# A change to a kernel

A Trainium2 kernel in raw Bass. Each change is traced through the code before it is run; then its result is given, and at the end why.

## The inputs

From the reference program:

~~~python
D_MODEL = 1024
BATCH = 1
SEQ = 512
DEPTH = 2
CHUNK = 64
D_MIX = D_MODEL
HEAD_DIM = 64
N_Q_HEADS = 8
N_KV_HEADS = 2
GQA_GROUP = N_Q_HEADS // N_KV_HEADS
D_ATTN = N_Q_HEADS * HEAD_DIM
D_KV = N_KV_HEADS * HEAD_DIM
WINDOW = 128
WINDOW_CHUNKS = WINDOW // CHUNK
ROPE_THETA = 10000.0
D_LRU = D_MIX - D_ATTN
LRU_BLOCKS = 8
LRU_BLOCK_DIM = D_LRU // LRU_BLOCKS
LRU_CONV_WIDTH = 4
LRU_C = 8.0
D_IN_PROJ = D_ATTN + 2 * D_KV + 2 * D_LRU
D_FF = 3 * D_MODEL
FFN_CONV_WIDTH = 3
N_MOD = 6
NORM_EPS = 1e-6
MASK_VALUE = -1e30
kernel_name = "hybrid_swa_sink_rglru_convffn_sandwich_adaln"
~~~

The reference program's inputs, by name, type and shape:

~~~text
x: float32 [1, 512, 1024]
c: float32 [1, 1024]
positions: int32 [1, 512]
ada_w: float32 [2, 1024, 6144]
ada_b: float32 [2, 6144]
mix_pre_g: float32 [2, 1024]
mix_post_g: float32 [2, 1024]
w_in: float32 [2, 1024, 1792]
attn_sinks: float32 [2, 8]
lru_conv_w: float32 [2, 4, 512]
lru_conv_b: float32 [2, 512]
lru_w_a: float32 [2, 8, 64, 64]
lru_b_a: float32 [2, 512]
lru_w_x: float32 [2, 8, 64, 64]
lru_b_x: float32 [2, 512]
lru_lambda: float32 [2, 512]
grp_g_attn: float32 [2, 512]
grp_g_lru: float32 [2, 512]
w_out: float32 [2, 1024, 1024]
ffn_pre_g: float32 [2, 1024]
ffn_post_g: float32 [2, 1024]
ffn_w_up: float32 [2, 1024, 6144]
ffn_conv_w: float32 [2, 3, 6144]
ffn_conv_b: float32 [2, 6144]
ffn_w_down: float32 [2, 3072, 1024]
~~~

## The kernel

This version passes the check below. Parts that the changes do not touch are left out, as marked.

~~~python
import numpy as np
import concourse.bass as bass
from concourse import mybir
from contextlib import ExitStack
P = 128
DEPTH, SEQ, D = 2, 512, 1024
CHUNK, HD, NQ, NKV = 64, 64, 8, 2
D_ATTN, D_LRU = 512, 512
DFF = 3072
EPS = 1e-6
MASK = -1e30
THETA = 10000.0
KT = D // P
AT, LT = D_ATTN // P, D_LRU // P
# ... lines 15 to 18 left out
NPROJ = len(PROJ)
NOUT = KT
GSTEP = 3 * KT
NCH = NPROJ + NOUT + GROUPS * GSTEP
# ... lines 23 to 26 left out
COLS = {}
# ... lines 28 to 57 left out
GRP = 6
SLOTS_W = 6
PE_SHIFT = (1, 3, 5, 7)
SLAB = GRP * P
HALF = SEQ // 2
BACK = 2
def build(nc, A):
# ... lines 65 to 67 left out
    with ctx:
        top = [(nc.sbuf_base + 31) // 32 * 32]
        def at(name, shape, offset, dt=fp32):
# ... lines 71 to 81 left out
        mH = sb("mH", [P, KT, SEQ], fp32r)
        mL = sb("mL", [P, KT, SEQ], fp32r)
        y = sb("y", [P, KT * SEQ])
        I = sb("I", [P, 4, SEQ])
# ... lines 86 to 90 left out
        hH = sb("hH", [P, KT, SEQ], fp32r)
        hL = sb("hL", [P, KT, SEQ], fp32r)
# ... lines 93 to 104 left out
        R = sb("R", [P, 4, SEQ])
        kd = sb("kd", [P, CHUNK + SEQ])
# ... lines 107 to 121 left out
        ps = ctx.enter_context(nc.psum_tensor("ps", [P, 8 * SEQ], fp32))
        def bank(b, n=1):
            return ps[:, b * SEQ:(b + n) * SEQ]
        def xt(j):
            return x[:, j * SEQ:(j + 1) * SEQ]
        def yt(j):
            return y[:, j * SEQ:(j + 1) * SEQ]
# ... lines 129 to 134 left out
        probsT = [scr[:, :], adaw[:, 1, :]]
# ... lines 136 to 141 left out
        y4 = y[:, :].rearrange("p (j t) -> p j t", j=KT)
# ... lines 143 to 148 left out
        RING = [n for n in range(DEPTH * NCH) if n not in SIDE]
        def ring_next(n, ahead):
            at_ = RING.index(n) + ahead
# ... lines 152 to 158 left out
        def low_of(n):
            if n in SIDE:
                return [hH, hL][SIDE.index(n) % 2][:, 4:6, :].rearrange("p a b -> p (a b)")
            return wL[:, slot(n) * KT * P:(slot(n) + 1) * KT * P]
        def high_of(n):
            if n in SIDE:
                return [hH, hL][SIDE.index(n) % 2][:, 6:8, :].rearrange("p a b -> p (a b)")
# ... lines 166 to 172 left out
        def block_pair(n, kt):
            if n < GRP:
                at_ = slice(kt * SLAB + n * P, kt * SLAB + (n + 1) * P)
                return wH[:, at_], wL[:, at_]
            return high_of(n)[:, kt * P:(kt + 1) * P], low_of(n)[:, kt * P:(kt + 1) * P]
        def w_no(n):
            return n - GRP + 1
# ... lines 180 to 200 left out
        edge = sb("edge", [P, GRP, BACK])
        bias2 = tiny[:, 72:88].rearrange("p (l c) -> p l c", l=DEPTH)
        sqo = [sb("sqo0", [P, SEQ])[:, :], sb("sqo1", [P, SEQ])[:, :], sq[:, :], ssq]
        nil = sb("nil", [P, P], fp32r)
# ... lines 205 to 234 left out
        x_base, taps_done, rope_done = sem("x_base"), sem("taps_done"), sem("rope_done")
# ... lines 236 to 254 left out
        def pair_done(l, stage, h, i):
            if h == 0:
                return half_done, halves_before(l, stage) + i + 1
            first = [0, NPROJ, FFN0, NCH - GRP][stage]
            return chunk_done, l * NCH + first + 2 * i + 2
        def pair_bank(h, i):
            return bank([[0, 1, 2, 6], [3, 4, 5, 7]][h][i])
        def part_of(h):
            return slice(h * HALF, (h + 1) * HALF)
# ... lines 264 to 268 left out
        def h_ready(l, k, h, j):
            return KT + (2 * l + k) * 2 * KT + h * KT + j + 1
        def add_no(l, k, s):
            return l * sum(ADDS) + k * ADDS[0] + s + 1
        def lru_no(l, j):
# ... lines 274 to 279 stand in the diff
        O_BANK = 4
        VALUE_BANK = [2, 3]
        def up_bank(u):
            return u if u in (6, 7) else u % 4
        def dn_no(l, g, j):
            return l * ((GROUPS - 1) * KT + 2) + g * KT + j + 1
        def f_no(l, u):
            return l * (2 * PAIRS - GRP) + u - GRP + 1
        FIRST_X = PROJ.index("x")
# ... lines 289 to 299 left out
        for _g in range(GROUPS):
            for _p in range(GRP // 2 if _g == 0 else 0, KT):
                _n = 2 if _g == 0 and _p < GRP else 1
# ... lines 303 to 318 left out
        def _(sp):
# ... lines 320 to 335 left out
            def refill(n):
                if n is None:
                    return
                if n < 2 * GRP:
                    sp.wait_ge(*[(group_kt, 2), (group_kt, 3), (group_kt, 4), (group_kt, 6),
                                 (chunk_done, GRP), (chunk_done, GRP)][slot(n)])
# ... lines 342 to 352 left out
            refill(GRP)
            refill(GRP + 1)
# ... lines 355 to 362 left out
            for n in range(GRP + 2, 2 * GRP):
                refill(n)
            for l in range(DEPTH):
                for i in range(NCH):
                    if l == 0 and i < GRP:
# ... lines 368 to 370 left out
                    if i in (NPROJ - 1, NCH - KT - 1):
                        first = l * NCH + (NPROJ + NOUT if i == NPROJ - 1 else NCH) - 2
                        sp.wait_ge(chunk_done, l * NCH + i + 1)
                        load(first)
                        load(first + 1)
            out4 = A["out"].rearrange("p (j t) -> p j t", j=KT)
            for h in range(2):
                for q in range(2):
                    sp.wait_ge(x_half, 2 * (norm_half(DEPTH - 1, 1, h) - 1) + q + 1)
                    sp.dma_start(out4[:, 4 * q:4 * q + 4, part_of(h)],
                                 x4[:, 4 * q:4 * q + 4, part_of(h)]).then_inc(stored, 16)
            sp.wait_ge(stored, 16 * 4)
        @block.gpsimd
        def _(pool):
# ... lines 385 to 393 left out
            const(kd[:, 0:CHUNK], 0.0)
# ... lines 395 to 400 left out
            def link(ins):
                W.mark(ins)
                pool.wait_ge(pool_self, W.n)
# ... lines 404 to 437 left out
        def _(act):
# ... lines 439 to 456 left out
            def post_root(l, k, h):
                at_ = slice(2 * h, 2 * h + 2)
                if k == 0:
                    act.wait_ge(var_ready, 2 * l + h + 1)
                    nc.scalar.activation(sdp[:, at_], var4[:, at_], ACT.Sqrt).then_inc(post_sd, 1)
# ... lines 462 to 481 left out
            nc.scalar.activation(nil[:, :], ones[:, :], ACT.Copy, scale=0.0).then_inc(nil_ready, 1)
# ... lines 483 to 516 left out
            def in_swaps(l, h, i):
# ... lines 518 to 522 left out
                if rope_no(l, h, i) > 2:
                    act.wait_ge(rope_done, rope_no(l, h, i) - 2)
                if i == 2:
                    if h == 0:
                        act.wait_ge(v_pad, l + 1)
                    nc.scalar.activation(vT[:, CHUNK + h * HALF:CHUNK + (h + 1) * HALF],
                                         pair_bank(h, i)[:, HALF:2 * HALF], ACT.Copy).then_inc(v_copied, 1)
# ... lines 530 to 534 left out
            for l in range(DEPTH):
                B = l * NCH
# ... lines 537 to 587 left out
                def copy_pt(t):
# ... lines 589 to 591 left out
                    nc.scalar.activation(probsT[t % 2], bank(4, 2), ACT.Copy).then_inc(pt_copied, 1)
# ... lines 593 to 600 left out
                def lru_square(j):
                    act.wait_ge(l_ready, l * LT + j + 1)
                    nc.scalar.activation(I[:, j, :], yt(AT + j), ACT.Square).then_inc(lsq_ready, 1)
                def lru_high(j):
                    act.wait_ge(lru_tmp, lru_no(l, j))
                    nc.scalar.activation(mH[:, AT + j, :], yt(AT + j), ACT.Copy).then_inc(lru_hi, 1)
# ... lines 607 to 633 left out
                O0 = B + NPROJ
# ... lines 635 to 820 left out
                for g in range(GROUPS):
                    for c in range(GRP if g == 0 else 0, 2 * KT):
# ... lines 823 to 836 left out
                        if c % 2:
                            act.wait_ge(f_mul, f_no(l, u) // 2)
                            nc.scalar.activation(mH[:, p, :], I[:, 2 + p % 2, :], ACT.Copy).then_inc(act_hi, 1)
# ... lines 840 to 907 left out
        def _(dve):
            V = Tally(dve_self)
            TT, TS, STT = nc.vector.tensor_tensor, nc.vector.tensor_scalar, nc.vector.scalar_tensor_tensor
            def self_wait():
                dve.wait_ge(dve_self, V.n)
            def link(ins):
                V.mark(ins)
                self_wait()
            def lo_chunk(n):
# ... lines 917 to 919 left out
                TT(low_of(n), raw_of(n), high_of(n).bitcast(fp32), ALU.subtract).then_inc(w_lo, 1)
# ... lines 921 to 941 left out
            def factors(l, which):
# ... lines 943 to 945 left out
                if which % 2 == 0:
                    link(STT(out=fac[:, l, which, :], in0=m, scalar=1.0, in1=g, op0=ALU.add, op1=ALU.mult))
                else:
                    link(TT(fac[:, l, which, :], m, g, ALU.mult))
            def add_square(l, k, s, h):
                dve.wait_ge(sq_ready, add_no(l, k, s))
                TT(sum_of[h], sum_of[h], sqb[add_no(l, k, s) % 2], ALU.add).then_inc(sq_used, 1)
                dve.wait_ge(sq_used, add_no(l, k, s))
            def post_variance(l, h):
                dve.wait_ge(post_cols, norm_half(l, 0, h))
                at_ = slice(2 * h, 2 * h + 2)
                STT(out=var4[:, at_], in0=bank(STAT_BANK[h])[:, 0:2], scalar=1.0 / D, in1=eps_a[:, at_],
                    op0=ALU.mult, op1=ALU.add).then_inc(var_ready, 1)
            def post_recip(l, k, h):
                dve.wait_ge(post_sd, norm_half(l, k, h))
                at_ = slice(2 * h, 2 * h + 2)
                nc.vector.reciprocal(rsp[:, at_], sdp[:, at_]).then_inc(post_rs, 1)
            def x_update(l, k, h, q):
# ... lines 964 to 966 left out
                for j in range(4 * q, 4 * q + 4):
                    V.mark(STT(out=yt(j)[:, part_of(h)], in0=yt(j)[:, part_of(h)], scalar=fac[:, l, 2 * k + 1, j:j + 1],
                               in1=bank(POST_BANK[h])[:, 0:HALF], op0=ALU.mult, op1=ALU.mult))
                self_wait()
                xs, ys = x4[:, 4 * q:4 * q + 4, part_of(h)], y4[:, 4 * q:4 * q + 4, part_of(h)]
                TT(xs, xs, ys, ALU.add).then_inc(x_half, 1)
            def x_fold(l, k, h, q):
                dve.wait_ge(xsq_ready, 2 * (norm_half(l, k, h) - 1) + q + 1)
                TT(xsq[q][:, 0:2 * HALF], xsq[q][:, 0:2 * HALF], xsq[q][:, 2 * HALF:], ALU.add).then_inc(x_summed, 1)
            def x_recip(l, k, h):
                dve.wait_ge(x_sd, norm_half(l, k, h))
                at_ = slice(2 * h, 2 * h + 2)
                nc.vector.reciprocal(rsx[:, at_], sdx[:, at_]).then_inc(x_rs, 1)
            def tmp_half(l, k, h, j):
# ... lines 981 to 983 left out
                STT(out=yt(j)[:, part_of(h)], in0=xt(j)[:, part_of(h)], scalar=gains[:, j:j + 1],
                    in1=bank(X_BANK[h])[:, 0:HALF], op0=ALU.mult, op1=ALU.mult).then_inc(tmp_ready, 1)
            def lo_half(l, k, h, j):
                bias = mod[:, l * NMOD + 3, :] if k == 0 else mod[:, (l + 1) * NMOD, :]
                dve.wait_ge(hi_ready, h_ready(l, k, h, j))
                STT(out=hL[:, j, part_of(h)], in0=yt(j)[:, part_of(h)], scalar=bias[:, j:j + 1],
                    in1=hi_of(hL)[:, j, part_of(h)], op0=ALU.add, op1=ALU.subtract).then_inc(lo_ready, 1)
            def hi_of(dst):
                return (hH if dst is hL else mH)[:, :, :].bitcast(fp32)
            dve.wait_ge(early_in, 48)
            dve.wait_ge(c_exp, 1)
            link(TS(ctmp, ctmp, 1.0, None, ALU.add))
            link(nc.vector.reciprocal(ctmp, ctmp))
            TT(csil, craw, ctmp, ALU.mult).then_inc(csil_ready, 1)
            ang, turns = sinT[:, :], cosT[:, :]
            link(nc.vector.tensor_copy(turns, sq[:, :].bitcast(i32)))
            link(TS(ang, turns, freq, None, ALU.mult))
            def reduce_angle(unit):
                link(TS(turns, ang, 1.0 / (TWO_PI * unit), ROUND_MAGIC, ALU.mult, ALU.add))
                link(TS(turns, turns, ROUND_MAGIC, None, ALU.subtract))
                for piece in PI_PARTS:
                    link(STT(out=ang, in0=turns, scalar=-piece * unit, in1=ang, op0=ALU.mult, op1=ALU.add))
            reduce_angle(COARSE)
            for h in range(1, 4):
                dve.wait_ge(presq_ready, h + 1)
                TT(scr[:, :], scr[:, :], presq[h], ALU.add).then_inc(presq_used, 1)
                dve.wait_ge(presq_used, h)
            TT(ssq, scr[:, 0:SEQ], scr[:, SEQ:2 * SEQ], ALU.add).then_inc(ssq_ready, 1)
            dve.wait_ge(params_in, 16)
            gain_pre = par[:, 0, COLS["mix_pre"]:COLS["mix_pre"] + KT]
            link(STT(out=gain1, in0=bias_col(1), scalar=1.0, in1=gain_pre, op0=ALU.add, op1=ALU.mult))
            dve.wait_ge(csb_ready, 1)
            for kt in range(KT):
# ... lines 1017 to 1027 left out
                if kt == 0:
                    dve.wait_ge(sp_exp, 1)
                    link(TS(sp1[:, :, :], sp2[:, :, :], 2.0, None, ALU.add))
# ... lines 1031 to 1040 left out
                TT(mod[:, 0, kt:kt + 1], sums, bias_col(0, kt, 1), ALU.add).then_inc(shift_ready, 1)
                dve.wait_ge(slab_hi, kt + 1)
                TT(slab_of(wL, kt), slab_of(raw, kt), slab_of(wH, kt).bitcast(fp32), ALU.subtract).then_inc(slab_lo, 1)
                dve.wait_ge(shift_ready, kt + 1)
                dve.wait_ge(hi_ready, kt + 1)
                STT(out=hL[:, kt, :], in0=rt(kt), scalar=mod[:, 0, kt:kt + 1], in1=hi_of(hL)[:, kt, :],
# ... lines 1047 to 1051 left out
            lo_chunk(GRP)
            def rope(l, h, i):
                wide = 2 if i < 2 else 1
                cols = slice(0, wide * HALF)
                r = rope_no(l, h, i)
                t1 = [scr[:, SEQ:SEQ + wide * HALF], R[:, 3, 0:wide * HALF]][r % 2]
                t2 = swaps[r % 2][:, cols]
                turn = lambda table: table[:, part_of(h)].unsqueeze(1).broadcast_to([P, wide, HALF])
                both = lambda t: t.rearrange("p (j t) -> p j t", j=wide)
                dve.wait_ge(swap_ready, r)
                V.mark(TT(both(t1), both(pair_bank(h, i)[:, cols]), turn(cosT), ALU.mult))
# ... lines 1063 to 1072 stand in the diff
                def units(i):
                    if l == 0:
                        for u in UNITS.get(i, []):
                            mod_unit(u)
                def late(k, n):
                    if l == 0:
                        for u in range(3 * KT + k, 3 * KT + k + n):
                            mod_unit(u)
                def softmax(t):
                    m8, e8 = mx[t % 2], es[t % 2]
                    sink = par_l[:, COLS["sink"]:COLS["sink"] + NQ]
                    dve.wait_ge(s_mm, l * QT + t + 1)
# ... lines 1085 to 1091 stand in the diff
                def normalise(t):
                    sc = scores[t % 2].rearrange("p (s k) -> p s k", s=NQ)
                    e8, d8 = es[t % 2], den[t % 2]
                    dve.wait_ge(s_exp, l * QT + t + 1)
                    link(TT(d8, d8, e8, ALU.add))
                    link(nc.vector.reciprocal(d8, d8))
                    TT(sc, sc, d8.unsqueeze(2).broadcast_to([P, NQ, P]), ALU.mult).then_inc(p_ready, 1)
                def taps(j):
                    acc = bank(in_bank(FIRST_X + j))
                    dve.wait_ge(x_base, l * LT + j + 1)
                    for k in range(CONVW - 2, -1, -1):
                        back = CONVW - 1 - k
                        ins = STT(out=xc[:, j, back:], in0=acc[:, 0:SEQ - back],
                                  scalar=pcol(l, "lcw", k * LT + j), in1=xc[:, j, back:],
                                  op0=ALU.mult, op1=ALU.add)
                        if k:
                            link(ins)
                    ins.then_inc(taps_done, 1)
                def drives(j):
                    dve.wait_ge(aT_ready, l * LT + j + 1)
                    link(STT(out=R[:, j, :], in0=Adec[:, j, :], scalar=1.0, in1=R[:, j, :],
                             op0=ALU.add, op1=ALU.mult))
                    link(TS(Adec[:, j, :], R[:, j, :], -1.0, 1.0, ALU.mult, ALU.add))
# ... lines 1115 to 1120 left out
                def drive(j):
                    dve.wait_ge(root_ready, l + 1)
                    dve.wait_ge(gated_ready, l * LT + j + 1)
                    TT(I[:, j, :], I[:, j, :], R[:, j, :], ALU.mult).then_inc(drive_ready, 1)
                def scan(j):
                    dve.wait_ge(drive_ready, l * LT + j + 1)
                    nc.vector.tensor_tensor_scan(yt(AT + j), Adec[:, j, :], I[:, j, :], 0.0,
                                                 ALU.mult, ALU.add).then_inc(scan_done, 1)
                def product(j):
# ... lines 1130 to 1134 left out
                    TT(yt(AT + j), yt(AT + j), xc[:, j, :], ALU.mult).then_inc(l_ready, 1)
                def attn_low(t):
                    dve.wait_ge(attn_hi, l * QT + t + 1)
                    at_ = slice(t * P, (t + 1) * P)
                    for j in range(AT):
                        last = STT(out=mL[:, j, at_], in0=bank(O_BANK)[:, j * P:(j + 1) * P], scalar=pcol(l, "g_attn", j),
                                   in1=mH[:, j, at_].bitcast(fp32), op0=ALU.mult, op1=ALU.subtract)
                    last.then_inc(attn_lo, 1)
                def ratio_step():
                    dve.wait_ge(sd_ready, l + 2)
                    link(nc.vector.reciprocal(rs8[:, 0:2 * QT], sd8[:, 0:2 * QT]))
                    TT(ratio, sd8[:, 0:QT], rs8[:, QT:2 * QT], ALU.mult).then_inc(rs_ready, 1)
                    V.mark(STT(out=eps_a, in0=sd8[:, 0:QT], scalar=EPS, in1=sd8[:, 0:QT], op0=ALU.mult, op1=ALU.mult))
                def lru_scaled(j):
                    dve.wait_ge(rb_ready, l + 2)
                    STT(out=yt(AT + j), in0=yt(AT + j), scalar=pcol(l, "g_lru", j), in1=bank(7),
                        op0=ALU.mult, op1=ALU.mult).then_inc(lru_tmp, 1)
                def lru_low(j):
                    dve.wait_ge(lru_hi, lru_no(l, j))
                    TT(mL[:, AT + j, :], yt(AT + j), mH[:, AT + j, :].bitcast(fp32), ALU.subtract).then_inc(lru_lo, 1)
                O0 = B + NPROJ
                if l == 0:
                    dve.wait_ge(rope_ready, 1)
                    nc.vector.memset(vT[:, 0:CHUNK], 0.0).then_inc(v_pad, 1)
# ... lines 1159 to 1185 left out
                    lo_chunk(O0)
# ... lines 1187 to 1190 left out
                    lo_chunk(O0 + 1)
# ... lines 1192 to 1194 left out
                    lo_chunk(O0 + 2)
# ... lines 1196 to 1204 left out
                    lo_chunk(O0 + 3)
# ... lines 1206 to 1304 left out
                def pair_taps(h, p):
                    dve.wait_ge(p_base, l * 6 + 3 * h + p + 1)
                    at_ = h * HALF
                    for back in (1, BACK):
                        for c in (2 * p, 2 * p + 1):
                            col = p + (c % 2) * PAIRS
                            w = pcol(l, "fcw", (2 - back) * 2 * PAIRS + col)
                            buf, acc = R[:, c % 4, :], pair_bank(h, p)[:, (c % 2) * HALF:(c % 2 + 1) * HALF]
# ... lines 1313 to 1426 left out
                for g in range(GROUPS):
                    for c in range(GRP if g == 0 else 0, 2 * KT):
# ... lines 1429 to 1433 left out
                        buf, acc = R[:, c % 4, :], bank(up_bank(u))
# ... lines 1435 to 1440 left out
                        if c % 2:
                            dve.wait_ge(f_gelu, f_no(l, u) // 2)
                            dve.wait_ge(f_taps, f_no(l, u))
                            TT(I[:, 2 + p % 2, :], I[:, p % 2, :], buf, ALU.mult).then_inc(f_mul, 1)
# ... lines 1445 to 1451 left out
                    for j in range(KT):
                        n = B + down_no(g, j)
                        dve.wait_ge(chunk_done, n + 1)
                        acc = bank(4 + j % 2)
                        if g == 0:
                            nc.vector.tensor_copy(yt(j), acc).then_inc(dn_read, 1)
                        else:
                            TT(yt(j), acc, yt(j), ALU.add).then_inc(dn_read, 1)
# ... lines 1460 to 1464 left out
                def down_full(j):
                    dve.wait_ge(chunk_done, D0 + j + 1)
                    TT(yt(j), bank(4 + j % 2), yt(j), ALU.add).then_inc(dn_read, 1)
                def down_half(h, i):
                    dve.wait_ge(*pair_done(l, DOWN_, h, i))
                    ys = y4[:, 2 + 2 * i:4 + 2 * i, part_of(h)]
                    TT(ys, pair_bank(h, i).rearrange("p (j t) -> p j t", j=2), ys, ALU.add).then_inc(dn_half, 1)
                def fold_full(h):
                    link(TT(sum_of[h][:, 0:HALF], sum_of[h][:, 0:HALF], sum_full[:, part_of(h)], ALU.add))
# ... lines 1474 to 1481 left out
                TT(sum_full, sum_full, sqb[add_no(l, 1, 0) % 2], ALU.add).then_inc(sq_used, 1)
# ... lines 1483 to 1544 left out
                nc.vector.memset(vT[:, 0:CHUNK], 0.0).then_inc(v_pad, 1)
# ... lines 1546 to 1565 left out
        def _(pe):
            def mm(out, a, b, start, stop, **kw):
                return nc.tensor.matmul(out, a, b, start=start, stop=stop, **kw)
            def tile_products(acc, n, hi_, lo_, ready=None, midway=None):
                pe.wait_ge(w_lo, w_no(n))
                for kt in range(KT):
                    if midway and kt == KT // 2:
                        midway()
                    a, al = block_pair(n, kt)
                    if ready:
                        hi_sem, hi_value, lo_sem, lo_value = ready(kt)
                        pe.wait_ge(hi_sem, hi_value)
                        mm(acc, a, hi_[:, kt, :], kt == 0, False)
                        mm(acc, al, hi_[:, kt, :], False, False)
                        pe.wait_ge(lo_sem, lo_value)
                        last = mm(acc, a, lo_[:, kt, :], False, kt == KT - 1)
                        continue
                    mm(acc, a, hi_[:, kt, :], kt == 0, False)
# ... lines 1584 to 1591 stand in the diff
                    first = opens and kt == kts[0]
                    final = closes and kt == KT - 1
# ... lines 1594 to 1607 stand in the diff
            def finish(last, h, c):
                if h:
                    last.then_inc(chunk_done, 1)
                elif c % 2:
                    last.then_inc(half_done, 1)
            def first_group():
                for kt in range(KT - 2):
                    pe.wait_ge(slab_lo, kt + 1)
                    pe.wait_ge(hi_ready, kt + 1)
# ... lines 1617 to 1631 stand in the diff
                        for kt in range(KT - 2, KT):
                            if h == 0 and c == 0:
                                pe.wait_ge(slab_lo, kt + 1)
                                pe.wait_ge(hi_ready, kt + 1)
                                pe.wait_ge(lo_ready, kt + 1)
                            last = half_products(pair_acc(h, c // 2, c), c, h, hH, hL, [kt], False, c % 2 == 1)
                        finish(last, h, c)
# ... lines 1639 to 1658 stand in the diff
                                             c % 2 == 1, ready(h) if c == 0 else None)
                        finish(last, h, c)
                    for c in range(4, GRP):
                        if h == 0:
                            pe.wait_ge(w_lo, w_no(n0 + c))
                        half_products(pair_acc(h, c // 2, c), n0 + c, h, hH, hL, range(KT // 2), True, False)
                        between(h, KT + GRP + c)
                        last = half_products(pair_acc(h, c // 2, c), n0 + c, h, hH, hL, range(KT // 2, KT), False, True)
                        finish(last, h, c)
                        between(h, KT + c)
            def norm_cols():
                pe.wait_ge(ssq_ready, 1)
                for t in range(QT):
                    last = mm(bank(7)[:, t:t + 1], ssq[:, t * P:(t + 1) * P], ones[:, 0:1], True, True)
                last.then_inc(cols_ready, 1)
            def half_sums(h, at_, src):
                for t in range(2):
                    for g in range(2):
                        first = g * HALF + t * P
                        last = mm(bank(STAT_BANK[h])[:, at_ + t:at_ + t + 1], src[:, first:first + P], ones[:, 0:1],
                                  g == 0, g == 1)
                return last
            def half_spread(b, h, rs):
                for t in range(2):
                    last = mm(bank(b)[:, t * P:(t + 1) * P], rs[:, 2 * h + t:2 * h + t + 1].broadcast_to([P, P]),
# ... lines 1684 to 1691 left out
            def x_sums_mm(l, k, h):
                pe.wait_ge(x_summed, 2 * norm_half(l, k, h))
                for t in range(2):
                    for g in range(4):
                        first = g % 2 * HALF + t * P
                        last = mm(bank(STAT_BANK[h])[:, 2 + t:3 + t], xsq[g // 2][:, first:first + P], ones[:, 0:1],
# ... lines 1698 to 1702 left out
            def norm_spread(m, b, rs=rs8):
# ... lines 1704 to 1706 left out
                for t in range(QT):
                    last = mm(bank(b)[:, t * P:(t + 1) * P], rs[:, t:t + 1].broadcast_to([P, P]), ident[:, :], True, True)
                last.then_inc(rb_ready, 1)
            def shift_sums(kt):
                pe.wait_ge(stage_in[2 * kt + 1], 16)
                for k in range(KT):
                    last = mm(bank(7)[:, 8 + kt:9 + kt], stage[:, 2 * kt + 1, k * P:(k + 1) * P], csil[:, k:k + 1],
# ... lines 1714 to 1718 left out
            for kt in range(KT):
                last = mm(bank(6, 2)[:, kt * P:(kt + 1) * P], csil[:, kt:kt + 1].broadcast_to([P, P]), ident[:, :],
                          True, True)
            last.then_inc(csil_mm, 1)
# ... lines 1723 to 1731 stand in the diff
            shift_sums(1)
            for l in range(DEPTH):
                B = l * NCH
                def gates(j):
# ... lines 1736 to 1742 left out
                    mm(bank(ba), gw[:, j, :], xc[:, j, :], True, True)
                    mm(bank(bx), gw[:, LT + j, :], xc[:, j, :], True, True).then_inc(gate_mm, 1)
                def values(h):
                    pe.wait_ge(v_copied, 2 * l + h + 1)
                    pe.wait_ge(rope_done, rope_no(l, h, 2) if h == 0 else rope_no(l, h, 0))
                    for w in range(4):
                        first = (4 * h + w) * CHUNK
                        last = nc.tensor.transpose(bank(VALUE_BANK[h])[:, w * P:(w + 1) * P],
                                                   vT[:, first:first + P], ident[:, :])
                    last.then_inc(vw_mm, 1)
                def scores_mm(t):
# ... lines 1754 to 1766 stand in the diff
                    if t == 0:
                        pe.wait_ge(rope_done, (l + 1) * GRP)
                    else:
                        pe.wait_ge(attn_lo, l * QT + t)
                    for s in range(NQ):
                        last = nc.tensor.transpose(bank(4, 2)[:, s * P:(s + 1) * P],
                                                   scores[t % 2][:, s * P:(s + 1) * P], ident[:, :])
                    last.then_inc(pt_mm, 1)
                def outputs_mm(t):
# ... lines 1776 to 1788 stand in the diff
                        pe.wait_ge(w_lo, w_no(B + i))
                        if i >= GRP + 2:
                            if i - 2 < FIRST_G:
                                pe.wait_ge(taps_done, l * LT + i - 2 - FIRST_X + 1)
                            else:
                                pe.wait_ge(g_copied, l * LT + i - 2 - FIRST_G + 1)
                    acc = bank(in_bank(i))
                    for kt in range(part * KT // 2, (part + 1) * KT // 2):
                        a, al = block_pair(B + i, kt)
                        mm(acc, a, hH[:, kt, :], kt == 0, False)
                        mm(acc, a, hL[:, kt, :], False, False)
                        last = mm(acc, al, hH[:, kt, :], False, kt == KT - 1)
                    if part:
                        last.then_inc(chunk_done, 1)
                O0, U0 = B + NPROJ, B + FFN0
                lru_ready = lambda kt: (lru_hi, lru_no(l, kt - AT), lru_lo, lru_no(l, kt - AT))
                def attn_products(h, c):
                    if c == 0:
                        if h == 0:
                            pe.wait_ge(s_exp, (l + 1) * QT)
                            pe.wait_ge(gates_done, (l + 1) * LT)
                        pe.wait_ge(attn_hi, l * QT + 2 * h + 2)
# ... lines 1811 to 1819 stand in the diff
                def attn_cols(t, final=False):
                    pe.wait_ge(o_squared, l * QT + t + 1)
                    for j in range(AT):
                        last = mm(bank(6)[:, t:t + 1], sqo[t][:, j * P:(j + 1) * P], ones[:, 0:1], False,
                                  final and j == AT - 1)
                    if final:
                        last.then_inc(cols_ready, 1)
                def lru_cols(j, final=False):
                    pe.wait_ge(lsq_ready, l * LT + j + 1)
                    for t in range(QT):
                        last = mm(bank(6)[:, QT + t:QT + t + 1], I[:, j, t * P:(t + 1) * P], ones[:, 0:1], False,
                                  final and t == QT - 1)
                    if final:
# ... lines 1833 to 1948 left out
                for h in range(2):
# ... lines 1950 to 1957 left out
                    for c in range(GRP, NOUT):
                        if h == 0:
                            pe.wait_ge(w_lo, w_no(O0 + c))
                        last = half_products(pair_acc(h, c // 2, c), O0 + c, h, mH, mL, range(KT), True, True)
# ... lines 1962 to 1964 left out
                def statistics(k):
                    def between(h, at_):
                        if h:
                            return
                        if at_ == 1:
                            post_sums_mm(l, k, 1)
                        if at_ == 3:
                            post_spread(l, k, 1)
                        if at_ == KT + 4:
                            x_sums_mm(l, k, 1)
                        if at_ == KT + GRP + 5:
# ... lines 1976 to 1978 left out
                for g in range(GROUPS):
                    for c in range(GRP if g == 0 else 0, 2 * KT):
# ... lines 1981 to 1983 left out
                        elif u >= 12:
                            pe.wait_ge(f_taps, f_no(l, u - 4))
                        tile_products(bank(up_bank(u)), B + up_no(g, c), hH, hL)
                    for j in range(KT if g < GROUPS - 1 else 2):
                        if j >= 2 or g > 0:
                            pe.wait_ge(dn_read, dn_no(l, g, j) - 2)
                        elif j == 0:
# ... lines 1991 to 1993 left out
                        tile_products(bank(4 + j % 2), B + down_no(g, j), mH, mL, ready)
                D0 = B + down_no(GROUPS - 1, 0)
                for h in range(2):
                    for c in range(2, KT):
# ... lines 1998 to 2002 left out
                        elif c == 4:
                            pe.wait_ge(dn_read, dn_no(l, GROUPS - 1, 1))
                        half_products(pair_acc(h, i, c), D0 + c, h, mH, mL, range(KT // 2), True, False)
# ... lines 2006 to 2009 left out
                        last = half_products(pair_acc(h, i, c), D0 + c, h, mH, mL, range(KT // 2, KT), False, True)
# ... lines 2011 to 2020 left out
def columns(a):
    a = np.asarray(a)
    return np.swapaxes(a.reshape(*a.shape[:-1], a.shape[-1] // P, P), -1, -2)
def kernel(**inputs):
    import concourse.bacc as bacc
    from concourse.bass_utils import run_bass_kernel_spmd
    a = {k: np.asarray(v) for k, v in inputs.items()}
    L = DEPTH
# ... lines 2029 to 2031 left out
    stream = np.empty((L, NCH, P, KT, P), np.float32)
    kv = NKV * HD
    starts = {"q": 0, "k": D_ATTN, "v": D_ATTN + kv, "x": D_ATTN + 2 * kv, "g": D_ATTN + 2 * kv + D_LRU}
    by_pair = np.concatenate([np.arange(h * HD, (h + 1) * HD) for h in HEADS])
    for l in range(L):
# ... lines 2037 to 2043 left out
        stream[l, NPROJ:NPROJ + NOUT] = tiles(np.concatenate([a["w_out"][l][by_pair], a["w_out"][l][D_ATTN:]]), KT)
        up = tiles(a["ffn_w_up"][l], KT)
        down = tiles(a["ffn_w_down"][l], PAIRS)
        at = NPROJ + NOUT
# ... lines 2048 to 2054 left out
    stream = stream.reshape(L * NCH, P, KT * P)
    slabs = np.ascontiguousarray(stream[:GRP].reshape(GRP, P, KT, P).transpose(2, 1, 0, 3)).reshape(KT, P, SLAB)
    ada = a["ada_w"].reshape(L, D, NMOD, KT, P).transpose(0, 2, 3, 4, 1)
    ada = np.ascontiguousarray(ada).reshape(L * NMOD * KT, P, D)
    blocks = a["ada_w"][0].reshape(KT, P, NMOD, KT, P)
    for kt in PE_SHIFT:
        ada[kt] = blocks[:, :, 0, kt, :].transpose(1, 0, 2).reshape(P, D)
    gw = np.zeros((L, P, 2 * LT, P), np.float32)
# ... lines 2063 to 2068 left out
    par = np.empty((L, P, NPAR), np.float32)
    def put(name, cols):
        par[:, :, COLS[name]:COLS[name] + cols.shape[-1]] = cols
    for name, key in [("mix_pre", "mix_pre_g"), ("mix_post", "mix_post_g"), ("ffn_pre", "ffn_pre_g"),
                      ("ffn_post", "ffn_post_g"), ("g_lru", "grp_g_lru"),
                      ("lcb", "lru_conv_b"), ("ba", "lru_b_a"), ("bx", "lru_b_x"), ("lam", "lru_lambda"),
                      ("fcb", "ffn_conv_b"), ("ada_b", "ada_b")]:
        put(name, columns(a[key]))
# ... lines 2077 to 2083 stand in the diff
        "in_w": stream, "in_w0": slabs, "in_ada": ada, "in_gw": gw, "in_par": par,
        "in_x": np.ascontiguousarray(a["x"][0].reshape(SEQ, KT, P).transpose(2, 1, 0)).reshape(P, KT * SEQ),
        "in_c": np.ascontiguousarray(columns(a["c"][0])),
        "in_pos": np.ascontiguousarray(np.broadcast_to(a["positions"][0][None, :], (P, SEQ))),
        "in_inv_freq": np.tile(inv, P // half).reshape(P, 1),
# ... lines 2089 to 2097 left out
    return np.ascontiguousarray(out.reshape(P, KT, SEQ).transpose(2, 1, 0)).reshape(1, SEQ, D)
~~~

## The check

Each version is built for the chip and then run in the instruction-level simulator with its race detector on. The run must end, and the outputs must be finite and agree with the reference within bounds. A version can fail by a data race, a semaphore race, a deadlock, NaN or inf, wrong values, a read of memory that it has not written, or a refusal by the build. The simulator fills memory that was never written with NaN and refuses most reads of bytes that still belong to an earlier tile. The race detector takes semaphore waits and drains, with what follows from them, as order. Queue order serves between TensorE's matmuls and transposes, except in the row-tile case below; on another engine it does not order a compute instruction's write after an earlier compute instruction's read, whatever the distance. It also counts as data races, when nothing orders them, two engines on one PSUM bank and 32-partition quadrant, reads included; two matmuls from different row tiles of one tiling mode into one bank and quadrant; and two Pool instructions in which different Q7 cores both read or both write the same 16 partitions, the cores being counted from each operand's start partition. A wait on an engine's compute instruction covers its earlier compute instructions. Most reads of SBUF or PSUM bytes last written under another tensor's name are refused, padding included.

## Change 1, to the kernel above

~~~diff
--- before.py
+++ after.py
@@ -274,6 +274,19 @@
             return l * LT + j + 1
         def rope_no(l, h, i):
             return l * GRP + h * (GRP // 2) + i + 1
+        def score_tile(half, kv, two):
+            return kv * AT + half * (AT // 2) + two
+        def two_heads(two, w):
+            first = two * 2 * SEQ + w * P
+            return y[:, first:first + P]
+        def turned(j, n, h):
+            first = j // 2 * 2 * SEQ + h * SEQ + j % 2 * CHUNK
+            step = 2 * SEQ - CHUNK if j % 2 else CHUNK
+            if n == 1:
+                rows = y[:, first:first + SEQ].rearrange("p (w m q) -> p w m q", w=4, m=2)
+                return rows[:, :, 0, :]
+            rows = y[:, first:first + n * step].rearrange("p (j r) -> p j r", j=n)[:, :, 0:SEQ]
+            return rows.rearrange("p j (w m q) -> p j w m q", w=4, m=2)[:, :, :, 0, :]
         def in_bank(i):
             return 6 + i % 2
         GATE_BANKS = (2, 3)
@@ -1063,10 +1076,14 @@
                 link(TT(both(t2), both(t2), turn(sinT), ALU.mult))
                 if i == 0:
                     TT(kd[:, CHUNK + h * HALF:CHUNK + (h + 1) * HALF], t1[:, 0:HALF], t2[:, 0:HALF], ALU.add)
-                    TT(yt(0)[:, part_of(h)], t1[:, HALF:], t2[:, HALF:], ALU.add).then_inc(rope_done, 1)
+                    windows = lambda t: t[:, HALF:].rearrange("p (w q) -> p w q", w=4)
+                    TT(turned(0, 1, h), windows(t1), windows(t2), ALU.add).then_inc(rope_done, 1)
+                elif i == 1:
+                    windows = lambda t: t.rearrange("p (j w q) -> p j w q", j=2, w=4)
+                    TT(turned(1, 2, h), windows(t1), windows(t2), ALU.add).then_inc(rope_done, 1)
                 else:
-                    first = 2 * i - 1
-                    TT(y4[:, first:first + wide, part_of(h)], both(t1), both(t2), ALU.add).then_inc(rope_done, 1)
+                    windows = lambda t: t.rearrange("p (w q) -> p w q", w=4)
+                    TT(turned(3, 1, h), windows(t1), windows(t2), ALU.add).then_inc(rope_done, 1)
             for l in range(DEPTH):
                 B = l * NCH
                 par_l = par[:, l, :]
@@ -1085,7 +1102,8 @@
                     raw_s = bank(0, 2).rearrange("p (s k) -> p s k", s=NQ)
                     if t == 0:
                         dve.wait_ge(sp_ready, 1)
-                        link(nc.vector.memset(raw_s[0:CHUNK, :, 0:CHUNK], MASK))
+                        by_half = bank(0, 2).rearrange("p (v f j k) -> p v f j k", v=NKV, f=2, j=AT // 2)
+                        link(nc.vector.memset(by_half[:, :, 0, :, 0:CHUNK], MASK))
                     link(nc.vector.tensor_reduce(m8, raw_s, AX.X, ALU.max))
                     link(STT(out=m8, in0=m8, scalar=-HD ** -0.5, in1=nsink[l], op0=ALU.mult, op1=ALU.min))
                     TT(e8, sink, m8, ALU.add).then_inc(s_sub, 1)
@@ -1584,8 +1602,8 @@
                     mm(acc, a, lo_[:, kt, :], False, False)
                     last = mm(acc, al, hi_[:, kt, :], False, kt == KT - 1)
                 last.then_inc(chunk_done, 1)
-            def open_bank(h, i):
-                mm(pair_bank(h, i), nil[:, :], nil[:, 0:1].broadcast_to([P, SEQ]), True, False)
+            def pair_mm(out, a, b, start, stop):
+                return nc.tensor.matmul(out, a, b, start=start, stop=stop, skip_group_check=True)
             def half_products(acc, n, h, hi_, lo_, kts, opens, closes, ready=None):
                 for kt in kts:
                     a, al = block_pair(n, kt)
@@ -1594,14 +1612,14 @@
                     if ready:
                         hi_sem, hi_value, lo_sem, lo_value = ready(kt)
                         pe.wait_ge(hi_sem, hi_value)
-                        mm(acc, a, hi_[:, kt, part_of(h)], first, False)
-                        mm(acc, al, hi_[:, kt, part_of(h)], False, False)
+                        pair_mm(acc, a, hi_[:, kt, part_of(h)], first, False)
+                        pair_mm(acc, al, hi_[:, kt, part_of(h)], False, False)
                         pe.wait_ge(lo_sem, lo_value)
-                        last = mm(acc, a, lo_[:, kt, part_of(h)], False, final)
+                        last = pair_mm(acc, a, lo_[:, kt, part_of(h)], False, final)
                         continue
-                    mm(acc, a, hi_[:, kt, part_of(h)], first, False)
-                    mm(acc, a, lo_[:, kt, part_of(h)], False, False)
-                    last = mm(acc, al, hi_[:, kt, part_of(h)], False, final)
+                    pair_mm(acc, a, hi_[:, kt, part_of(h)], first, False)
+                    pair_mm(acc, a, lo_[:, kt, part_of(h)], False, False)
+                    last = pair_mm(acc, al, hi_[:, kt, part_of(h)], False, final)
                 return last
             def pair_acc(h, i, c):
                 return pair_bank(h, i)[:, (c % 2) * HALF:(c % 2 + 1) * HALF]
@@ -1617,15 +1635,15 @@
                     for c in range(GRP):
                         a, al = block_pair(c, kt)
                         for h in range(2):
-                            mm(pair_acc(h, c // 2, c), a, hH[:, kt, part_of(h)], False, False)
-                            mm(pair_acc(h, c // 2, c), al, hH[:, kt, part_of(h)], False, False)
+                            pair_mm(pair_acc(h, c // 2, c), a, hH[:, kt, part_of(h)], kt == 0 and c % 2 == 0, False)
+                            pair_mm(pair_acc(h, c // 2, c), al, hH[:, kt, part_of(h)], False, False)
                     if kt + 2 in PE_SHIFT:
                         shift_sums(kt + 2)
                     pe.wait_ge(lo_ready, kt + 1)
                     for c in range(GRP):
                         a, al = block_pair(c, kt)
                         for h in range(2):
-                            last = mm(pair_acc(h, c // 2, c), a, hL[:, kt, part_of(h)], False, False)
+                            last = pair_mm(pair_acc(h, c // 2, c), a, hL[:, kt, part_of(h)], False, False)
                     last.then_inc(group_kt, 1)
                 for h in range(2):
                     for c in range(GRP):
@@ -1639,20 +1657,18 @@
             def next_group(n0, l, k, between):
                 ready = lambda h: lambda kt: (hi_ready, h_ready(l, k, h, kt), lo_ready, h_ready(l, k, h, kt))
                 for h in range(2):
-                    open_bank(h, 0)
-                    open_bank(h, 1)
                     for kt in range(KT - 2):
                         pe.wait_ge(hi_ready, h_ready(l, k, h, kt))
                         for c in range(4):
                             if h == 0 and kt == 0:
                                 pe.wait_ge(w_lo, w_no(n0 + c))
                             a, al = block_pair(n0 + c, kt)
-                            mm(pair_acc(h, c // 2, c), a, hH[:, kt, part_of(h)], False, False)
-                            mm(pair_acc(h, c // 2, c), al, hH[:, kt, part_of(h)], False, False)
+                            pair_mm(pair_acc(h, c // 2, c), a, hH[:, kt, part_of(h)], kt == 0 and c % 2 == 0, False)
+                            pair_mm(pair_acc(h, c // 2, c), al, hH[:, kt, part_of(h)], False, False)
                         pe.wait_ge(lo_ready, h_ready(l, k, h, kt))
                         for c in range(4):
                             a, al = block_pair(n0 + c, kt)
-                            mm(pair_acc(h, c // 2, c), a, hL[:, kt, part_of(h)], False, False)
+                            pair_mm(pair_acc(h, c // 2, c), a, hL[:, kt, part_of(h)], False, False)
                         between(h, kt)
                     for c in range(4):
                         last = half_products(pair_acc(h, c // 2, c), n0 + c, h, hH, hL, [KT - 2, KT - 1], False,
@@ -1723,9 +1739,6 @@
             for h in range(2):
                 for i in range(GRP // 2):
                     mm(pair_bank(h, i), nil[:, :], nil[:, 0:1].broadcast_to([P, SEQ]), True, True)
-            for h in range(2):
-                for i in range(GRP // 2):
-                    open_bank(h, i)
             pe.wait_ge(csb_ready, 1)
             norm_cols()
             norm_spread(0, 6)
@@ -1754,13 +1767,14 @@
                     pe.wait_ge(rope_done, rope_no(l, t // 2, 2))
                     if t:
                         pe.wait_ge(s_exp, l * QT + t)
-                    for s in range(NQ):
-                        at_ = HD * (s // AT)
-                        for half in range(2):
-                            w = (2 * t + half) * CHUNK
-                            last = mm(bank(0, 2)[half * CHUNK:(half + 1) * CHUNK, s * P:(s + 1) * P],
-                                      yt(s % AT)[at_:at_ + HD, w:w + CHUNK],
-                                      kd[at_:at_ + HD, w:w + P], True, True)
+                    for half in range(2):
+                        w = (2 * t + half) * CHUNK
+                        for two in range(AT // 2):
+                            for kv in range(NKV):
+                                at_, s = HD * kv, score_tile(half, kv, two)
+                                last = mm(bank(0, 2)[:, s * P:(s + 1) * P],
+                                          two_heads(two, 2 * t + half)[at_:at_ + HD, :],
+                                          kd[at_:at_ + HD, w:w + P], True, True)
                     last.then_inc(s_mm, 1)
                 def probs_transposed(t):
                     pe.wait_ge(p_ready, l * QT + t + 1)
@@ -1776,13 +1790,13 @@
                     pe.wait_ge(pt_copied, l * QT + t + 1)
                     if t == 0:
                         pe.wait_ge(vw_ready, 2 * l + 2)
-                    pt = probsT[t % 2].rearrange("p (s q) -> p s q", s=NQ)
+                    pt = probsT[t % 2].rearrange("p (g j q) -> p g j q", g=NQ // 2, j=AT)
                     o4 = bank(O_BANK).rearrange("p (j q) -> p j q", j=AT)
                     for kv in range(NKV):
                         for half in range(2):
                             last = mm(o4[HD * kv:HD * (kv + 1), :, half * CHUNK:(half + 1) * CHUNK],
                                       vw[:, 2 * t + half, kv * HD:(kv + 1) * HD],
-                                      pt[:, kv * AT:(kv + 1) * AT, half * CHUNK:(half + 1) * CHUNK], True, True)
+                                      pt[:, score_tile(half, kv, 0) // 2, :, :], True, True)
                     last.then_inc(o_mm, 1)
                 def in_tile(i, part):
                     if part == 0:
@@ -1811,9 +1825,7 @@
                         pe.wait_ge(attn_lo, l * QT + 2 * h + 2)
                     if h == 0:
                         pe.wait_ge(w_lo, w_no(O0 + c))
-                    if c % 2 == 0:
-                        open_bank(h, c // 2)
-                    half_products(pair_acc(h, c // 2, c), O0 + c, h, mH, mL, range(AT), False, False)
+                    half_products(pair_acc(h, c // 2, c), O0 + c, h, mH, mL, range(AT), c % 2 == 0, False)
                 def open_cols():
                     pe.wait_ge(g_copied, l * LT + LT - 1)
                     mm(bank(6)[:, 0:2 * QT], nil[:, :], nil[:, 0:2 * QT], True, False)
@@ -2077,7 +2089,9 @@
     put("g_attn", columns(a["grp_g_attn"][:, by_pair]))
     put("lcw", columns(a["lru_conv_w"].reshape(L, CONVW * D_LRU)))
     put("fcw", columns(a["ffn_conv_w"].reshape(L, FCONV * 2 * DFF)))
-    put("sink", np.broadcast_to(a["attn_sinks"][:, None, :], (L, P, NQ)))
+    row_head = np.array([[kv * AT + 2 * two + p // CHUNK for kv in range(NKV) for _ in range(2) for two in range(AT // 2)]
+                         for p in range(P)])
+    put("sink", a["attn_sinks"][:, row_head])
     half = HD // 2
     inv = (THETA ** (-np.arange(0, HD, 2, dtype=np.float64) / HD)).astype(np.float32)
     arrays = {
~~~

### Trace

1. Hunks in order.
- Helpers `score_tile`, `two_heads`, `turned`: index arithmetic, the last two over `y` [128, 4096].
- `rope`: roped q goes to `turned(...)` instead of `yt`/`y4` halves; `rope_done` increments kept.
- `softmax`: the t == 0 mask memset covers all partitions of the half-0 tiles, banks 0-1.
- PE: `open_bank` removed, `pair_mm` (skip_group_check) added; `half_products`, `first_group`, `next_group`, `attn_products` now open a bank with `start` on the even chunk.
- `scores_mm`: 8 matmuls of 128 output rows into banks 0-1 instead of 16 of 64.
- `outputs_mm`: new view of `probsT`.
- Host: the sink becomes a per-row table.

2. Layout of `turned`. For j=0, h=0, `first` = 0, and rows split as w=4, m=2, q=64 with m=0 kept: columns 0-63, 128-191, 256-319, 384-447. For j=3, h=1, `first` = 1024+512+64 = 1600, and the last column written is 1600+384+63 = 2047. For j=1, n=2, h=1, `first` = 576, step 960, so j=2 starts at 1536 = 1024+512, which is its proper place; the slice ends at 576+1920 = 2496, inside 4096. `[:, :, 0:SEQ]` gives [128, 2, 512], then [128, 2, 4, 64]. All writes stay below 2048, clear of `yt(AT + j)`.

3. Shapes in `rope`. At i=0, `t[:, HALF:]` is 256 columns, 4×64, matching [128, 4, 64]. At i=1, 512 columns make 2×4×64. At i=2, `wide` is 1, and 256 columns make 4×64. At most three free dimensions per operand, which fits the three 3-D patterns the Trainium skill's vector pages give a two-tensor instruction, partitions being carried apart. The i=0 `kd` write stays before the instruction that increments `rope_done`.

4. Do scores read what rope wrote? `two_heads(two, w)` is columns two·1024 + w·128, 128 wide: 64 of head j=2·two, then 64 of j=2·two+1, window w. With t=0, w is 0 and 1; with t=1, 2 and 3: all from h=0, covered by `rope_no(l, t // 2, 2)`. With t=3, w is 6 and 7, offset 512+256 and 512+384, from h=1, covered by the t//2 = 1 wait. The keys slice `kd[..., w:w + P]` is unchanged, ending at 448+128 = 576 = CHUNK+SEQ.

5. Row tiles: stationary operands start at partition 0 (kv=0) or 64 (kv=1), K=64. Could both reach one bank? `score_tile` is kv·4 + half·2 + two, so kv=0 gives s=0..3 (bank 0) and kv=1 gives s=4..7 (bank 1). The loop alternates kv, hence banks; no bank receives two row tiles here. Each matmul is `True, True`; the Trainium skill's PSUM page says `first_mm` clears bits, not data, so earlier tiles in the bank survive.

6. Mask. `by_half` splits s as v, f, j with strides 4, 2, 1, the same as kv, half, two. f=0 is window 0 at t=0, and its first 64 keys are the pad. Masking all 128 rows is now right, since both row halves are heads of that same window. Output is fp32, a legal PSUM write; `s_mm` is waited before it and `link` waits after.

7. Sink. Row p of tile s holds head kv·4 + 2·two + p//64. The comprehension iterates kv, then half (`_`), then two, which is s order. `a["attn_sinks"][:, row_head]` is [L, 128, 8], as `put` needs.

8. Transposes put keys on partitions and columns s·128 + jj·64 + q. The view `(g j q)`, g=4, j=4, q=64, gives g = kv·2+half and j = 2·two+jj. `score_tile(half, kv, 0) // 2` is 0, 1, 2, 3 for (kv, half) = (0,0), (0,1), (1,0), (1,1). The operand is [128, 4, 64] and the output `o4[64 partitions, 4, 64]`; N=256 fits a bank. The output layout by j and position is as before, so `attn_low` and the permuted `w_out` still agree.

9. Bank opening without the zero matmul. In `first_group` at kt=0, c=0 starts bank pair 0 and clears all its bits; c=1, `start` False, finds its columns clear and overwrites, then adds. At kt=1 all starts are False. c=2 and c=4 do likewise for their banks, for both h. In `next_group`, c=0 and c=2 open and c=1 and c=3 follow before kt=1. In `attn_products`, `c % 2 == 0` opens at kts[0]=0; c odd passes False. PE matmuls complete in program order, so the clear precedes the odd overwrite. For c=4 and 5 of `next_group`, each opens, but c=4 has finished before c=5 clears bits: data stays.

10. Waits lost with `open_bank`: none stood inside it. The first write into a bank now falls after `hi_ready` and `w_lo`, later than before. The initial `True, True` zero matmuls remain. The calls to `open_bank` in the printed PE code are all replaced; a call in an omitted stretch cannot be seen. `nil` is still needed by `open_cols` and still written by ACT.

11. Does a new y column clash with another holder? Formerly h=0 rope touched only columns 0-255 of each `yt(j)`. Now h=0 writes also reach columns 256-511 of `yt(0)` and `yt(2)`. In layer 1 those columns hold the h=1 norm temporaries: `tmp_half` writes `yt(j)[:, part_of(h)]` and `lo_half` reads it after `hi_ready`. If `rope(1, 0, 0)` came before `tmp_half` for h=1, the roped q would be overwritten; that would mean wrong values.

12. Can printed lines force an order? PE's `between` at `KT + GRP + 5` falls after chunks 0-3 of h=0, so rope pairs 0 and 1 may be ready on the PE side before the last h=1 statistics hook. The decisive order is DVE program order around lines 1483-1565, which is left out. If all h=1 `lo_half` calls precede the ropes, their `hi_ready` waits also order ACT's reads. No printed line shows the bad order, and none excludes it.

13. Later reuse of y by the out projection: could an h=0 evacuation destroy q of h=1? `attn_products` at c=0, h=0 waits `s_exp, (l + 1) * QT`, and each `s_exp` follows its `s_mm`. Thus all scores are read before any out-projection result exists. In layer 0 the h-normalised input covers both halves before any first chunk finishes, since `first_group` needs every kt of hi and lo.

14. Weighing: layout, mask, sink, transposed view, row-tile banks and accumulation bits all agree. The riskiest access is `TT(turned(0, 1, h), ...)` at l=1, h=0 on columns 256-447; its closing order lies in omitted DVE lines, so it is only a possibility. The riskiest visible one, the alternating row tiles, is closed by `return kv * AT + half * (AT // 2) + two`. The forecast is a pass, with wrong values as the main alternative.

Verdict before the run: it passes the check (chance of passing: 64 in 100).

### Result

The version passed the check.

## Why change 1 passed

A near version failed with a data race:

~~~text
PsumBankConflict: PSUM bank conflict (core 0): PE WRITE(ps) and the earlier PE WRITE(ps) both use PSUM bank 0, partitions 0-31, and nothing orders them: the earlier instruction is PE instruction #391 and engine PE is only synchronized with PE instructions through #306. PSUM collision: two Tensor Engine matmuls from different row tiles (stationary operands at SBUF partitions 0 and 64, tiling mode 64x128) write the same PSUM bank quadrant (partitions 0-127 and 0-127) without ordering. The PE array runs different row tiles of one tiling mode concurrently; on trn2 this is NRT error 1004 (PSUM_COLLISION) at 4 or more fp32 columns per matmul and silently wrong sums at 1-2 columns.
[cut]
~~~

From that version to this one:

~~~diff
--- before.py
+++ after.py
@@ -276,5 +276,5 @@
             return l * GRP + h * (GRP // 2) + i + 1
         def score_tile(half, kv, two):
-            return half * AT + kv * (AT // 2) + two
+            return kv * AT + half * (AT // 2) + two
         def two_heads(two, w):
             first = two * 2 * SEQ + w * P
@@ -1103,5 +1103,6 @@
                     if t == 0:
                         dve.wait_ge(sp_ready, 1)
-                        link(nc.vector.memset(raw_s[:, 0:NQ // 2, 0:CHUNK], MASK))
+                        by_half = bank(0, 2).rearrange("p (v f j k) -> p v f j k", v=NKV, f=2, j=AT // 2)
+                        link(nc.vector.memset(by_half[:, :, 0, :, 0:CHUNK], MASK))
                     link(nc.vector.tensor_reduce(m8, raw_s, AX.X, ALU.max))
                     link(STT(out=m8, in0=m8, scalar=-HD ** -0.5, in1=nsink[l], op0=ALU.mult, op1=ALU.min))
@@ -2089,5 +2090,5 @@
     put("lcw", columns(a["lru_conv_w"].reshape(L, CONVW * D_LRU)))
     put("fcw", columns(a["ffn_conv_w"].reshape(L, FCONV * 2 * DFF)))
-    row_head = np.array([[kv * AT + 2 * two + p // CHUNK for _ in range(2) for kv in range(NKV) for two in range(AT // 2)]
+    row_head = np.array([[kv * AT + 2 * two + p // CHUNK for kv in range(NKV) for _ in range(2) for two in range(AT // 2)]
                          for p in range(P)])
     put("sink", a["attn_sinks"][:, row_head])
~~~

The riskiest spot is `scores_mm`. With K=64, its stationary operand `two_heads(...)[at_:at_ + HD, :]` starts at partition 0 for kv=0 and at 64 for kv=1, so the matmuls use two row tiles. The inner loop alternates kv with no wait between. The output tile `s` is 128 columns wide, four to a bank.

`return kv * AT + half * (AT // 2) + two` keeps the banks apart: kv=0 gives s=0-3, all in bank 0, and kv=1 gives s=4-7, all in bank 1. The kernel before the change had the same separation through `at_ = HD * (s // AT)`.

The near version used `half * AT + kv * (AT // 2) + two`. For half=0, kv=0 gives s=0,1 and kv=1 gives s=2,3, all in bank 0. Its message names exactly this: stationary operands at partitions 0 and 64, mode 64x128, both writing bank 0. The pair is likely the first matmuls on s=0 and s=2; the message gives #391 but no source line.

The deciding rule is in the check, in the message and in the Trainium skill's PSUM page: different row tiles may not write one bank and quadrant at the same time. That page reports error 1004, or silently wrong sums, on trn2. Disjoint columns do not help, and queue order does not serve across row tiles of one tiling mode in one bank and quadrant. The near version on a chip: not run.

The trace in hindsight. The forecast was right. Step 5 decided it: it counted kv=0 to bank 0 and kv=1 to bank 1. Step 10 is false in "The first write into a bank now falls after `hi_ready` and `w_lo`, later than before": in `attn_products` the removed `open_bank` already stood below its waits, so nothing moved later there, and `first_group` waits `slab_lo`, not `w_lo`. The later order does hold in `next_group`, where `w_lo` is waited for h=0 only.

Steps 11 and 12 rested on left-out DVE lines. The pass settles that doubt for the simulator: the h=0 rope writes into columns 256-511 of `yt(0)` and `yt(2)` raced with nothing and spoiled no values. It also shows that no call to `open_bank` in a left-out line broke the run.

To carry over. When a change renumbers score tiles for matmuls with K=64, work out each output's bank for each stationary start partition, and check that no bank gets two row tiles with nothing ordering them.
